# A change to a kernel

A Trainium2 kernel in Tile. Each change is traced through the code before it is run; then its result is given, and at the end why.

## The inputs

From the reference program:

~~~python
D_MODEL = 2048
BATCH = 1
SEQ = 256
DEPTH = 1
CHUNK = 64
N_META = 16
Q_BLOCK = 128
EPS = 1e-6
D_SSM = D_MODEL // 2
SSM_GROUP = 16
N_SSM_GROUPS = D_SSM // SSM_GROUP
SSM_STATE = 64
DT_MIN = 1e-3
DT_MAX = 1e-1
MLA_HEADS = 8
QK_NOPE = 128
QK_ROPE = 64
V_HEAD = 128
Q_LORA = 512
KV_LORA = 256
D_ATTN = MLA_HEADS * V_HEAD
ROPE_BASE = 10000.0
D_MIX = D_SSM + D_ATTN
D_IN = D_SSM + Q_LORA + KV_LORA + QK_ROPE
D_FF = 5504
CONV_W = 3
kernel_name = "hybrid_s5_mla_convffn_block"
_first_inputs = setup_inputs
_narrow_inputs = setup_inputs
~~~

The reference program's inputs, by name, type and shape:

~~~text
x: float32 [1, 256, 2048]
meta_tokens: float32 [16, 2048]
mix_norm: float32 [1, 2048]
w_in: float32 [1, 2048, 1856]
lam_re: float32 [1, 64, 64]
lam_im: float32 [1, 64, 64]
log_dt: float32 [1, 64]
b_re: float32 [1, 64, 64, 16]
b_im: float32 [1, 64, 64, 16]
c_re: float32 [1, 64, 16, 64]
c_im: float32 [1, 64, 16, 64]
d_skip: float32 [1, 1024]
w_glu: float32 [1, 1024, 1024]
b_glu: float32 [1, 1024]
q_a_norm: float32 [1, 512]
w_q_b: float32 [1, 512, 1536]
kv_a_norm: float32 [1, 256]
w_kv_b: float32 [1, 256, 2048]
out_norm_ssm: float32 [1, 1024]
out_norm_attn: float32 [1, 1024]
w_out: float32 [1, 2048, 2048]
ffn_norm: float32 [1, 2048]
w_up: float32 [1, 2048, 11008]
conv_w: float32 [1, 3, 5504]
conv_b: float32 [1, 5504]
w_down: float32 [1, 5504, 2048]
final_norm: float32 [2048]
~~~

## The kernel

This version passes the check below. Parts that the changes do not touch are left out, as marked.

~~~python
import math
import numpy as np
import concourse.bass as bass
import concourse.tile as tile
from concourse import mybir
from concourse.masks import make_identity
F32 = mybir.dt.float32
F32R = mybir.dt.float32r
BF16 = mybir.dt.bfloat16
I32 = mybir.dt.int32
AF = mybir.ActivationFunctionType
ALU = mybir.AluOpType
AX = mybir.AxisListType
PSUM = bass.MemoryType.PSUM
P = 128
RAW_BUFS = 4
SPLIT_BUFS = 3
D = 2048
KT = D // P
SEQ = 256
META = 16
L = SEQ + META
T0 = META - 2
TG = L - T0
DS = 1024
ST = DS // P
QL = 512
KVL = 256
H = 8
NOPE = 128
ROPE = 64
VH = 128
FF = 5504
FT = FF // P
EPS = 1e-6
SCALE = 1.0 / math.sqrt(NOPE + ROPE)
NEG = -1.0e30
G = 64
C = 16
NQ = G // 2
Q = 4
NJ = L // Q
VEC = {}
# ... lines 44 to 48 left out
NV = _o
TWO_PI_A = 6.28125
TWO_PI_B = float((np.array([2 * math.pi - TWO_PI_A], np.float32).view(np.uint32) & np.uint32(0xFFFFF000)).view(np.float32)[0])
TWO_PI_C = float(np.float32(2 * math.pi - TWO_PI_A - TWO_PI_B))
MAGIC = 12582912.0
LN2_A = 0.693359375
LN2_B = math.log(2.0) - LN2_A
CB = 8
class Stream:
    def __init__(self, nc, pool, src):
        self.nc, self.pool, self.src = nc, pool, src
        self.total = src.shape[0]
        self.loaded, self.split, self.left, self.n, self.first = [], [], [], 0, True
        self.done, self.half = 0, 28
    def load(self):
        n = self.n
        self.n += 1
        raw = self.pool.tile([P, CB, P], F32, name=f"raw{n}", tag="raw", bufs=RAW_BUFS)
        for i in range(2 if n == 0 else 1):
            part = slice(4 * i, 4 * i + 4) if n == 0 else slice(0, CB)
            dma = self.nc.sync.dma_start(out=raw[:, part].rearrange("p a b -> p (a b)"),
                                         in_=self.src[n][:, part.start * P:part.stop * P])
            self.last = dma.ins
        self.loaded.append(raw)
    def ahead(self, n):
        nc = self.nc
        while len(self.split) < n:
# ... lines 76 to 80 left out
            wh = self.pool.tile([P, CB, P], F32R, name="wh", tag="wh", bufs=SPLIT_BUFS)
            wl = self.pool.tile([P, CB, P], F32R, name="wl", tag="wl", bufs=SPLIT_BUFS)
# ... lines 83 to 97 left out
    def chunk(self):
        self.ahead(1)
        self.done += 1
        return self.split.pop(0)
    def blocks(self, n):
        k = 0
        while k < n:
            if not self.left:
                wh, wl = self.chunk()
                self.left = [(wh[:, i], wl[:, i]) for i in range(CB)]
                self.ahead(self.look)
            m = min(len(self.left), n - k)
            part, self.left = self.left[:m], self.left[m:]
            yield k, part
            k += m
            self.tick(0.33 * m)
    def gemm(self, ps, xs, start=True, stop=True):
        pe, n = self.nc.tensor, len(xs)
        for k, part in self.blocks(n):
            for i, (wh, wl) in enumerate(part):
                xh, xl = xs[k + i]
                pe.matmul(ps, lhsT=wh, rhs=xh, start=start and k + i == 0, stop=False)
                pe.matmul(ps, lhsT=wh, rhs=xl, start=False, stop=False)
            for i, (wh, wl) in enumerate(part):
                pe.matmul(ps, lhsT=wl, rhs=xs[k + i][0], start=False, stop=stop and k + i == n - 1)
    def gemm_half(self, ps, xs):
        pe = self.nc.tensor
        assert self.done == self.half and not self.left
        both = self.chunk()
        self.ahead(self.look)
        for k, x in enumerate(xs):
            for i, x_ in enumerate(x):
                pe.matmul(ps, lhsT=both[k // CB][:, k % CB], rhs=x_,
                          start=k + i == 0, stop=k + i == len(xs))
            self.tick(0.23)
    def gemm_wide(self, ps, xs):
        pe, n = self.nc.tensor, len(xs)
        def heads(k, part):
            for i, (wh, wl) in enumerate(part):
                pe.matmul(ps, lhsT=wh, rhs=xs[k + i], start=k + i == 0, stop=k + i == n - 1)
        def tails(k, part):
            for i, (wh, wl) in enumerate(part):
                pe.matmul(ps[:, 0], lhsT=wl, rhs=xs[k + i][:, 0], start=False, stop=False)
        for k, part in self.blocks(n):
            for f in (heads, tails) if k == 0 else (tails, heads):
                f(k, part)
def body(tc, nc, A, out, dbg=None):
    from contextlib import ExitStack, nullcontext
    v, s, pe, gp = nc.vector, nc.scalar, nc.tensor, nc.gpsimd
    def dump(name, ap):
        if dbg and name in dbg:
            nc.sync.dma_start(out=dbg[name], in_=ap)
    with ExitStack() as top:
        const = top.enter_context(tc.tile_pool(name="const", bufs=1))
        wpool = top.enter_context(tc.tile_pool(name="wpool", bufs=1))
        pmm = top.enter_context(tc.tile_pool(name="pmm", bufs=1, space=PSUM))
        W = Stream(nc, wpool, A["w_stream"])
        def ps_mm(name):
            return pmm.tile([P, 512], F32, name=name, tag="mm", bufs=2)
        def ps_ax(name, tag="sc"):
            return pmm.tile([P, 512], F32, name=name, tag=tag, bufs=2)
        vec = const.tile([P, NV], F32, name="vec")
        hT = const.tile([P, KT, L], F32, name="hT")
        prm = const.tile([P, 3, NQ], F32, name="prm")
        Bp = const.tile([P, 2, NQ, C], F32, name="Bp", tag="Bp")
        Cp = const.tile([P, 2, NQ, C], F32, name="Cp")
        dsk = const.tile([P, NQ], F32, name="dsk")
        rot = const.tile([P, 2, L], F32, name="rot")
        own = const.tile([32, 2], F32, name="own")
        def load(dst, src):
            nc.sync.dma_start(out=dst, in_=src)
        def load_h(k0, k1):
            load(hT[:, k0:k1, :], A["hT"][:, k0:k1, :])
# ... lines 171 to 182 left out
        W.load()
        def col(name, k):
            o = VEC[name] + k
            return vec[:, o:o + 1]
        ones = const.tile([P, P], F32, name="ones")
        v.memset(ones, 1.0)
        wm = ps_ax("warm")
        for _ in range(11):
            pe.matmul(wm[:, 0:P], lhsT=ones, rhs=ones, start=True, stop=True)
        ident = const.tile([P, P], F32, name="ident")
        make_identity(nc, ident)
        mq = const.tile([1, P], BF16, name="mq")
        gp.memset(mq, 0.0)
        gp.memset(mq[:, 0:64], 1.0)
        mneg = const.tile([1, 64], BF16, name="mneg")
        gp.memset(mneg, NEG)
        chains = []
        def tick(us):
            for c in list(chains):
                c[1] -= us
                while c[1] <= 0 and c in chains:
                    more = next(c[0], None)
                    if more is None:
                        chains.remove(c)
                    else:
                        c[1] += more
        def start(chain, us=0.0):
            chains.append([chain, us])
        def drain():
            while chains:
                tick(1.0)
        W.tick, W.look = tick, 0
        def rstd_cols(acc, n, width, nt, name, by_root=False):
# ... lines 216 to 220 left out
            def tiny(i, dt=F32):
                return const.tile([P, 4], dt, name=f"{i}_{name}", tag=f"rs_{i}", bufs=2)[0:nt, 0:nb]
# ... lines 223 to 238 left out
        def rstd(acc, n, width, nt, name, got, wait=5.0, urgent=False):
            r = const.tile([P, L], F32, name=f"r_{name}", tag="rs_r", bufs=2)[:, :width]
            got.append(r)
            with tc.high_priority() if urgent else nullcontext():
                y = rstd_cols(acc, n, width, nt, name)
            yield wait
            with tc.high_priority() if urgent else nullcontext():
                ps = ps_ax(f"pb_{name}")
                for b in range(width // nt):
                    pe.matmul(ps[:, b * nt:(b + 1) * nt], lhsT=y[:, b:b + 1].to_broadcast([nt, P]),
                              rhs=ident[0:nt, 0:nt], start=True, stop=True)
                s.copy(out=r, in_=ps[:, :width])
        def preload(func, after):
            d = const.tile([1, 1], F32, name="tbl", tag="tbl")
            s.activation(out=d, in_=after, func=func)
        def square_add(acc, x, width, first, eng=v):
            sq = const.tile([P, L], F32, name="sq", tag="sq", bufs=2)[:, :width]
            s.activation(out=acc if first else sq, in_=x, func=AF.Square)
            if not first:
                eng.tensor_tensor(out=acc, in0=acc, in1=sq, op=ALU.add)
        MUL, ADD, SUB = ALU.mult, ALU.add, ALU.subtract
        def tt(o, a, b, op):
            v.tensor_tensor(out=o, in0=a, in1=b, op=op)
        mix = top.enter_context(ExitStack())
        s5x = ExitStack()
        s5 = s5x.enter_context(tc.tile_pool(name="s5", bufs=1))
        att = mix.enter_context(tc.tile_pool(name="att", bufs=1, side="right"))
        hgx = ExitStack()
        hgp = hgx.enter_context(tc.tile_pool(name="hg", bufs=1, side="right"))
        hgh = hgp.tile([P, KT, L], F32R, name="hgh")
        hgl = hgp.tile([P, KT, L], F32R, name="hgl")
        u = s5.tile([P, ST, L], F32, name="u", tag="u_nat")
        u4 = s5.tile([P, NQ, NJ], F32, name="u4", tag="u4")
        acc = const.tile([P, L], F32, name="ss_h", tag="ss", bufs=2)
# ... lines 273 to 285 left out
        got = []
        start(rstd(acc, D, L, 68, "h", got, 10.0, True), 4.0)
        def z_tile(m, ps):
            c0 = T0 if 8 <= m < 12 else 0
            (W.gemm if m < 14 else W.gemm_half)(ps[:, :L - c0],
                                                [(hgh[:, k, c0:], hgl[:, k, c0:]) for k in range(KT)])
            return ps
        first.append(z_tile(4, ps_ax("pz4", "py")))
        for t_, src in ((Bp, "ssm_b"), (Cp, "ssm_c")):
# ... lines 295 to 300 left out
        load(own, A["own"])
        drain()
        r0 = got[0]
        def small(name):
            return s5.tile([P, NQ], F32, name=name)
        def exp_exact(o, x, tag):
# ... lines 307 to 316 left out
            ki = s5.tile([P, NQ], I32, name=f"ki{tag}")
# ... lines 318 to 325 left out
        n_, sn, cs = small("n_"), small("sn"), small("cs")
        v.tensor_scalar(out=n_, in0=ai, scalar1=1.0 / (2 * math.pi), scalar2=MAGIC, op0=MUL, op1=ADD)
        v.tensor_scalar(out=n_, in0=n_, scalar1=MAGIC, scalar2=None, op0=SUB)
        for c_ in (TWO_PI_A, TWO_PI_B, TWO_PI_C):
# ... lines 330 to 337 left out
        pw = s5.tile([P, 2, NQ, 5], F32, name="pw")
# ... lines 339 to 353 left out
        A4, A8, A16 = (s5.tile([P, 2, 2, NQ], F32, name=n) for n in ("A4", "A8", "A16"))
        gp.tensor_copy(out=A4[:, 0, 0], in_=pw[:, 0, :, 4])
        gp.tensor_copy(out=A4[:, 1, 0], in_=pw[:, 1, :, 4])
# ... lines 357 to 382 left out
        Bb = s5.tile([P, 2, NQ, C], F32, name="Bb")
        t1 = s5.tile([P, NQ, C], F32, name="t1", tag="T0")
# ... lines 385 to 393 left out
        dump("Bb", Bb)
        dump("pw", pw)
        Xs = [s5.tile([P, 4, 2, 4, 2, C], F32, name=f"X{i}", tag=f"xy{3 * i}") for i in range(2)]
        for X in Xs:
            gp.memset(X[0:64, :, :, :, 1, :], 0.0)
            gp.memset(X[64:128, :, :, :, 0, :], 0.0)
        S = s5.tile([P, NJ, 2, NQ], F32, name="S", tag="S")
        lins = [s5.tile([P, 2, 4, P], F32, name=f"lin{i}", tag=f"xy{i + 1}") for i in range(2)]
        def gtt(o, a, b, op):
            gp.tensor_tensor(out=o, in0=a, in1=b, op=op)
        def products(a, bb, qs, n, mul=gtt):
            ar_, ai_ = (x.unsqueeze(3).to_broadcast([P, 4, n, C]) for x in a)
            br_, bi_ = (bb[:, c_, qs].unsqueeze(2).to_broadcast([P, 4, n, C]) for c_ in range(2))
            w_ = "U" if mul is tt else "T"
            T = [s5.tile([P, 4, n, C], F32, name=w_, tag=f"{w_}{i}") for i in range(4)]
            mul(T[0], br_, ar_, MUL)
            mul(T[1], bi_, ai_, MUL)
            mul(T[2], br_, ai_, MUL)
            mul(T[3], bi_, ar_, MUL)
            return T
        def ssm_spread(t0, n):
            for qd in range(4):
                for i in range(4):
                    src = u[32 * qd:32 * qd + 32, t0:t0 + n, i:L:Q]
                    dst = u4[32 * i:32 * i + 32, 4 * t0 + qd:4 * (t0 + n):4, :]
                    if (qd + i) % 2:
                        v.tensor_copy(out=dst, in_=src)
                    else:
                        s.copy(out=dst, in_=src)
        def ssm_in(b):
            qs = slice(4 * b, 4 * b + 4)
            f, X = (tt if b % 2 else gtt), Xs[b % 2]
            T = products([pw[:, c_, qs, 3::-1] for c_ in range(2)], Bb, qs, 4, f)
            for g2 in range(2):
                h_ = slice(64 * g2, 64 * g2 + 64)
                f(X[h_, :, 0, :, g2, :], T[0][h_], T[1][h_], SUB)
                f(X[h_, :, 1, :, g2, :], T[2][h_], T[3][h_], ADD)
            lin = lins[b % 2]
            for c_ in range(2):
                pt = ps_ax(f"ptx{b}_{c_}", "pt")
                for q in range(4):
                    pe.transpose(pt[:, q * P:(q + 1) * P], X[:, q, c_].rearrange("p i g c -> p (i g c)"), ident)
                s.copy(out=lin[:, c_].rearrange("p q n -> p (q n)"), in_=pt)
            for c_ in range(2):
                ps = ps_ax(f"psin{b}_{c_}", "py")
                for q in range(4):
                    pe.matmul(ps[:, q * NJ:(q + 1) * NJ], lhsT=lin[:, c_, q, :], rhs=u4[:, 4 * b + q, :],
                              start=True, stop=True)
                s.copy(out=S[:, :, c_, qs].rearrange("p j q -> p q j"),
                       in_=ps[:, :4 * NJ].rearrange("p (q j) -> p q j", q=4))
            R = s5.tile([P, 2, NJ // 2, 2, 4], F32, name="R", tag=f"Yd{b % 2}")
            for step, a_ in ((2, A4), (4, A8)):
                n = NJ // step
                T = [R[:, r, :n] for r in range(2)]
                to = S[:, step - 1::step, :, qs]
                for r in range(2):
                    f(T[r], S[:, step // 2 - 1::step, :, qs],
                      a_[:, r, :, qs].unsqueeze(1).to_broadcast([P, n, 2, 4]), MUL)
                f(to, to, T[0], ADD)
                f(to, to, T[1][:, :, ::-1], ADD)
        def rotate(dst, src, c0, w_):
            sw = att.tile([P, L], F32, name="sw", tag="sw", bufs=2)[:, :w_]
            for blk in range(4):
                a_, b_ = 32 * blk, 32 * (blk ^ 1)
                s.copy(out=sw[b_:b_ + 32], in_=src[a_:a_ + 32])
            tt(sw, sw, rot[:, 1, c0:c0 + w_], MUL)
            tt(dst, src, rot[:, 0, c0:c0 + w_], MUL)
            tt(dst, dst, sw, ADD)
        def norm_split(acc, src, n, width, feat, gname, hi, lo, tag, pace=0.0):
            got = []
            yield from rstd(acc, feat, width, 68 if width == L else 86, tag, got)
            r_ = got[0]
            for k in range(n):
                with tc.issue_after(W.last_lo) if pace else nullcontext():
                    v.scalar_tensor_tensor(out=src[:, k], in0=src[:, k], scalar=col(gname, k), in1=r_,
                                           op0=MUL, op1=MUL)
                s.copy(out=hi[:, k], in_=src[:, k])
                tt(lo[:, k], src[:, k], hi[:, k].bitcast(F32), SUB)
                if pace:
                    yield pace
        def new_acc(tag, width):
            return const.tile([P, L], F32, name=f"ss_{tag}", tag="ss", bufs=2)[:, :width]
        W.look = SPLIT_BUFS - 1
        qa = att.tile([P, 4, TG], F32, name="qa", tag="qa")
        kva = att.tile([P, 2, L], F32, name="kva", tag="kva")
        kr = att.tile([P, L], F32, name="kr")
        qahl = att.tile([P, 2, 4, TG], F32R, name="qahl", tag="yb")
        qah, qal = qahl[:, 0], qahl[:, 1]
        kvhl = att.tile([P, 2, 2, L], F32R, name="kvhl", tag="kvhl")
        kvh, kvl = kvhl[:, 0], kvhl[:, 1]
        for m in range(15):
# ... lines 485 to 488 left out
            tt(dst, ps[:, :w_], r0[:, c0:], MUL)
            if m == 14:
                sw = att.tile([P, L], F32, name="sw", tag="sw", bufs=2)
# ... lines 492 to 503 left out
            if m in (3, 5, 7):
                ssm_spread(*{3: (0, 4), 5: (4, 2), 7: (6, 2)}[m])
            for b in {6: (0,), 7: (1, 2), 8: (3, 4), 9: (5, 6), 10: (7,)}.get(m, ()):
                ssm_in(b)
        dump("u", u)
        dump("qa", qa)
        dump("kva", kva)
        dump("S", S)
        hgx.close()
        late = mix.enter_context(tc.tile_pool(name="late", bufs=1, side="right", reuse_waits="tile"))
        krt = late.tile([P, L], F32, name="krt", tag="p_", bufs=2)
        rotate(krt, kr, 0, L)
        krr = att.tile([P, 2, L], F32, name="krr", tag="kva")
# ... lines 517 to 519 left out
        def ps_any(i):
            return ps_ax("pqkv", ("pt", "py")[i // 2 % 2]) if i // 2 % 3 else ps_mm("pqkv")
        qn = late.tile([P, H, TG], F32, name="qn", tag="n1")
        qr = att.tile([P, 4, TG], F32, name="qr", tag="qa")
        kn = late.tile([P, H, L], F32, name="kn", tag="n2")
# ... lines 525 to 540 left out
        pm = late.tile([2, H, META], F32, name="pm")
        mx8 = late.tile([2, H], F32, name="mx8")
# ... lines 543 to 550 left out
        KB = ((0, 72), (72, 72), (144, 128))
        V = late.tile([P, 3, H * VH], F32, name="V", tag="V")
        for b, (t0, n) in enumerate(KB):
# ... lines 554 to 562 left out
        dump("qn", qn)
        dump("qr", qr)
        dump("kn", kn)
        dump("krr", krt)
        dump("V0", V[0:72, 0])
        Yall = [s5.tile([P, 2, 4, 2, 5, C], F32, name=f"Yall{i}", tag=f"xy{i}") for i in range(4)]
        for b in range(8):
            qs = slice(4 * b, 4 * b + 4)
            Yb = Yall[b // 2][:, b % 2]
            T = products([pw[:, c_, qs, :] for c_ in range(2)], Cp, qs, 5)
            gtt(Yb[:, :, 0], T[0], T[1], ADD)
            gtt(Yb[:, :, 1], T[3], T[2], SUB)
        yb = att.tile([P, H, TG], F32, name="yb", tag="yb")
        pmz = att.tile([2, H, P], F32, name="pmz", tag="kvhl")
        gp.memset(pmz, 0.0)
        tt(pmz[:, :, 0:META], pm, mx8.unsqueeze(2).to_broadcast([2, H, META]), MUL)
        BL = ((0, 144, 80, 2), (144, 272, 208, 130))
        prob, pTs, pys = {}, {}, {}
        def scores(h):
# ... lines 582 to 587 left out
            st = late.tile([P, 3, 2], F32, name="st", tag="st", bufs=3)
            p_ = late.tile([P, 416], F32, name="p_", tag="p_", bufs=2)
# ... lines 590 to 603 left out
        def turn(h):
            p_ = prob.pop(h)
            pt1, py = ps_ax(f"pt{h}", "pt"), ps_ax(f"py{h}", "py")
            for kb in range(2):
                for b in range(2):
                    pe.transpose(pt1[0:72, 256 * kb + P * b:256 * kb + P * b + P],
                                 p_[:, BL[b][0] + 72 * kb:BL[b][0] + 72 * kb + 72], ident)
            pe.transpose(py[:, 382:510], p_[:, 288:416], ident)
            pe.matmul(py[:, 510:512], lhsT=pmz[:, h, :], rhs=ident[0:2, 0:2], start=True, stop=True)
            pT = late.tile([P, 642], F32, name="pT", tag="pT", bufs=2)
            s.copy(out=pT[0:72, 130:642], in_=pt1[0:72])
            v.tensor_copy(out=pT[:, 0:130], in_=py[:, 382:512])
            pTs[h], pys[h] = pT, py
        def values(h):
            pT, py = pTs.pop(h), pys.pop(h)
            hs = slice(h * VH, (h + 1) * VH)
            pe.matmul(py[:, 0:TG], lhsT=V[0:72, 0, hs], rhs=pT[0:72, P:P + TG], start=True, stop=False)
            pe.matmul(py[:, 2:TG], lhsT=V[0:72, 1, hs], rhs=pT[0:72, P + TG:], start=False, stop=False)
            pe.matmul(py[:, P + 2:TG], lhsT=V[:, 2, hs], rhs=pT[:, 0:P], start=False, stop=True)
            s.copy(out=yb[:, h], in_=py[:, 0:TG])
            square_add(yacc, yb[:, h], TG, h == 0)
            if h == H - 1:
                preload(AF.Gelu_apprx_tanh, yb[0:1, h, 0:1])
# ... lines 627 to 634 left out
        dump("yb", yb)
        ybh = late.tile([P, H, TG], F32R, name="ybh", tag="n1")
        ybl = late.tile([P, H, TG], F32R, name="ybl", tag="n2")
        start(norm_split(yacc, yb, H, TG, DS, "oattn", ybh, ybl, "yb", 1.5), 3.0)
        def fill(mul, tag, lo, hi, step, a_):
            n, h_ = len(range(lo, hi, step)), step // 2
            T = [s5.tile([P, 4, 2, NQ], F32, name="T", tag=f"{tag}{i}")[:, :n] for i in range(2)]
            E = S[:, lo:hi:step]
            for r in range(2):
                mul(T[r], S[:, lo - h_:hi - h_:step], a_[:, r].unsqueeze(1).to_broadcast([P, n, 2, NQ]), MUL)
            mul(E, E, T[0], ADD)
            mul(E, E, T[1][:, :, ::-1], ADD)
        fill(gtt, "T", 2, 3, 2, A4)
        for n in range(1, NJ // 4):
            j = 4 * n + 3
            pr_ = s5.tile([P, 2, 2, NQ], F32, name="pr_", tag="pr_", bufs=2)
# ... lines 651 to 656 left out
        dump("Hs", S)
        y4 = s5.tile([P, NQ, NJ], F32, name="y4", tag="u_nat")
        for b in range(8):
            qs = slice(4 * b, 4 * b + 4)
            tt(y4[:, qs], u4[:, qs], dsk[:, qs].unsqueeze(2).to_broadcast([P, 4, NJ]), MUL)
        Yd = [s5.tile([P, 4, 2, 4, 2, C], F32, name=f"Yd{i}", tag=f"Yd{i}") for i in range(2)]
        lit = s5.tile([P, 2, 4, P], F32, name="lit")
        BB = const.tile([P, 2, 4, 2, 2, C], F32, name="BB", tag="Bp")
        for i in range(2):
            gp.memset(Yd[i][0:64, :, :, :, 1, :], 0.0)
            gp.memset(Yd[i][64:128, :, :, :, 0, :], 0.0)
        gp.memset(BB[0:64, :, :, :, 1, :], 0.0)
        gp.memset(BB[64:128, :, :, :, 0, :], 0.0)
        gp.memset(lit, 0.0)
        g = late.tile([P, ST, L], F32, name="g", tag="V")
        def kernel_block(b):
            qs = slice(4 * b, 4 * b + 4)
            Yb, Yo, li, Bd = Yall[b // 2][:, b % 2], Yd[b % 2], lit[:, b % 2], BB[:, b % 2]
            for g2 in range(2):
                h_ = slice(64 * g2, 64 * g2 + 64)
                for c_ in range(2):
                    gp.tensor_copy(out=Bd[h_, :, c_, g2, :], in_=Bb[h_, c_, qs, :])
                    s.copy(out=Yo[h_, :, c_, :, g2, :], in_=Yb[h_, :, c_, 1:5])
            pk = ps_ax(f"pki{b}", "pt")
            for q in range(4):
                for c_ in range(2):
                    pe.matmul(pk[0:32, q * 64:(q + 1) * 64], lhsT=Bd[:, q, c_].rearrange("p g c -> p (g c)"),
                              rhs=Yb[:, q, c_, 0:4].rearrange("p k c -> p (k c)"), start=c_ == 0, stop=c_ == 1)
            v.tensor_tensor(out=li[0:32].rearrange("p q (k g c) -> p (q k) g c", k=4, g=2),
                            in0=pk[0:32, 0:256].rearrange("p (q c) -> p q c", c=C).unsqueeze(2)
                            .to_broadcast([32, 16, 2, C]),
                            in1=own.unsqueeze(1).unsqueeze(3).to_broadcast([32, 16, 2, C]), op=MUL)
            for i in range(1, 4):
                (s.copy, v.tensor_copy, v.tensor_copy)[i - 1](
                    out=li[32 * i:32 * i + 32, :, 32 * i:], in_=li[0:32, :, :P - 32 * i])
        def ssm_out(b):
            qs = slice(4 * b, 4 * b + 4)
            Yo, li = Yd[b % 2], lit[:, b % 2]
            py = ps_ax(f"pyo{b}", "py")
            for q in range(4):
                o_ = py[:, q * NJ:(q + 1) * NJ]
                pe.matmul(o_, lhsT=li[:, q, :], rhs=u4[:, 4 * b + q, :], start=True, stop=False)
                for c_ in range(2):
                    pe.matmul(o_[:, 1:], lhsT=Yo[:, q, c_].rearrange("p i g c -> p (i g c)"),
                              rhs=S[:, 0:NJ - 1, c_, 4 * b + q], start=False, stop=c_ == 1)
            tt(y4[:, qs, :], y4[:, qs, :], py[:, :4 * NJ].rearrange("p (q j) -> p q j", q=4), ADD)
            s.activation(out=y4[:, qs, :], in_=y4[:, qs, :], func=AF.Gelu_apprx_tanh)
        def gather(t0, n):
            for qd in range(4):
                for i in range(4):
                    src = y4[32 * i:32 * i + 32, 4 * t0 + qd:4 * (t0 + n):4, :]
                    dst = g[32 * qd:32 * qd + 32, t0:t0 + n, i:L:Q]
                    if (qd + i) % 2:
                        v.tensor_copy(out=dst, in_=src)
                    else:
                        s.copy(out=dst, in_=src)
        def gelu_split():
            for t0 in range(0, ST, 4):
                gather(t0, 4)
                yield 1.0
            for k in range(ST):
                s.copy(out=ghl[:, 0, k], in_=g[:, k, T0:])
                tt(ghl[:, 1, k], g[:, k, T0:], ghl[:, 0, k].bitcast(F32), SUB)
                yield 0.6
        kernel_block(0)
        for b in range(8):
            if b < 7:
                kernel_block(b + 1)
            tick(3.4)
            ssm_out(b)
        dump("y4", y4)
        preload(AF.Sigmoid, y4[0:1, NQ - 1, NJ - 1:NJ])
        ghl = s5.tile([P, 2, ST, TG], F32R, name="ghl", tag="S")
        start(gelu_split())
        def w_out(xh, xl, ds_, then=None):
            for d in ds_:
                ps = ps_mm("po")
                W.gemm(ps[:, :TG], [(xh[:, k], xl[:, k]) for k in range(8)])
                tt(hT[:, d, T0:], hT[:, d, T0:], ps[:, :TG], ADD)
                if then:
                    then(d)
        w_out(ybh, ybl, range(7))
        drain()
        ya = s5.tile([P, ST, TG], F32, name="ya", tag="u_nat")
        acc = new_acc("ya", TG)
        for m in range(ST):
            ps = ps_mm("pg")
            W.gemm(ps[:, :TG], [(ghl[:, 0, k], ghl[:, 1, k]) for k in range(8)])
            sg = late.tile([P, TG], F32, name="sg", tag="p_", bufs=2)
            s.activation(out=sg, in_=ps[:, :TG], func=AF.Sigmoid, bias=col("bglu", m))
            tt(ya[:, m], g[:, m, T0:], sg, MUL)
            if m == ST - 1:
                preload(AF.Silu, sg[0:1, 0:1])
            square_add(acc, ya[:, m], TG, m == 0)
        yah = att.tile([P, ST, TG], F32R, name="yah", tag="yb")
        yal = late.tile([P, ST, TG], F32R, name="yal", tag="V")
        start(norm_split(acc, ya, ST, TG, DS, "ossm", yah, yal, "ya", 1.2), 4.0)
# ... lines 754 to 757 left out
        up = upx.enter_context(tc.tile_pool(name="up", bufs=1, reuse_waits="tile"))
        h2 = up.tile([P, KT, 2, TG], F32R, name="h2")
        h2h, h2l = h2[:, :, 0], h2[:, :, 1]
        acc = const.tile([P, L], F32, name="ss_f", tag="ss", bufs=2)[:, :TG]
        def split_h2(k):
            s.activation(out=h2h[:, k], in_=hT[:, k, T0:], func=AF.Copy, scale=col("ffn", k))
            v.scalar_tensor_tensor(out=h2l[:, k], in0=hT[:, k, T0:], scalar=col("ffn", k),
                                   in1=h2h[:, k].bitcast(F32), op0=MUL, op1=SUB)
            square_add(acc, hT[:, k, T0:], TG, k == 0)
        w_out(yah, yal, range(16), split_h2)
        dump("h2", hT[:, :, T0:])
        mix.close()
        fp = top.enter_context(tc.tile_pool(name="ffn", bufs=1, side="right", reuse_waits="tile"))
        mm = fp.tile([P, FT, 2, SEQ], F32R, name="mm")
        got = []
        start(rstd(acc, D, TG, 86, "f", got), 3.0)
        for f in range(FT):
# ... lines 775 to 779 left out
            gt = up.tile([P, TG], F32, name="gt", tag="gt", bufs=2)
            tt(gt, psg, r2, MUL)
            cv = up.tile([P, SEQ], F32, name="cv", tag="cv", bufs=2)
# ... lines 783 to 788 left out
            vl = up.tile([P, SEQ], F32, name="vl", tag="vl", bufs=2)
# ... lines 790 to 796 left out
        acc = const.tile([P, L], F32, name="ss_o", tag="ss", bufs=2)[:, :SEQ]
# ... lines 798 to 812 left out
        with tc.tile_pool(name="res", bufs=1, reuse_waits="tile") as rp:
            for d4 in range(4):
                for tb in range(2):
# ... lines 816 to 819 left out
                    o = rp.tile([P, 512], F32, name="o", tag=f"o{d4}{tb}")
# ... lines 821 to 825 left out
def layout(x, meta_tokens, mix_norm, w_in, lam_re, lam_im, log_dt, b_re, b_im, c_re, c_im, d_skip, w_glu, b_glu,
# ... lines 827 to 829 left out
    A = {}
    h = np.concatenate([meta_tokens, x[0]], axis=0)
    A["hT"] = f(h.T.reshape(KT, P, L).transpose(1, 0, 2))
    def blocks(w, cols):
        w = w[:, cols]
        k, m = w.shape
        return w.reshape(k // P, P, m // P, P).transpose(2, 0, 1, 3).reshape(-1, P, P)
# ... lines 837 to 842 left out
    qn = (hd * 192 + ar(128)[None]).ravel()
    qr = (hd * 192 + 128 + ar(64)[None]).ravel()
# ... lines 845 to 857 left out
    def vc(a):
        return a.reshape(-1, P).T
# ... lines 860 to 863 left out
    def st(a):
        a = a.reshape((NQ, 2, 64) + a.shape[2:])
        return a.transpose((1, 2, 0) + tuple(range(3, a.ndim))).reshape((P, NQ) + a.shape[3:])
# ... lines 867 to 869 left out
    A["own"] = np.repeat(np.eye(2, dtype=np.float32), C, axis=0)
    A["ssm_d"] = f(np.tile(d_skip[0].reshape(NQ, 32).T, (4, 1)))
# ... lines 872 to 877 left out
def kernel(**inputs):
# ... lines 879 to 882 left out
    aps = {k: nc.dram_tensor(f"in_{k}", a.shape, mybir.dt.from_np(a.dtype), kind="ExternalInput").ap()
           for k, a in arrays.items()}
    o = nc.dram_tensor("out_dram", (SEQ, D), F32, kind="ExternalOutput").ap()
# ... lines 886 to 891 left out
~~~

## The check

Each version is built for the chip and then run in the instruction-level simulator with its race detector on. The run must end, and the outputs must be finite and agree with the reference within bounds. A version can fail by a data race, a semaphore race, a deadlock, NaN or inf, wrong values, a read of memory that it has not written, or a refusal by the build. The simulator fills memory that was never written with NaN and refuses most reads of bytes that still belong to an earlier tile. Tile gives a tile its slot at its first write; tiles of one tag take their slots in the order in which the code first writes them, while other ready work may be reordered; a deadlock over slots is found when the kernel is built. The race detector takes semaphore waits and drains, with what follows from them, as order. Queue order serves between TensorE's matmuls and transposes, except in the row-tile case below; on another engine it does not order a compute instruction's write after an earlier compute instruction's read, whatever the distance. It also counts as data races, when nothing orders them, two engines on one PSUM bank and 32-partition quadrant, reads included; two matmuls from different row tiles of one tiling mode into one bank and quadrant; and two Pool instructions in which different Q7 cores both read or both write the same 16 partitions, the cores being counted from each operand's start partition. A wait on an engine's compute instruction covers its earlier compute instructions. Most reads of SBUF or PSUM bytes last written under another tensor's name are refused, padding included.

## Change 1, to the kernel above

~~~diff
--- before.py
+++ after.py
@@ -40,6 +40,10 @@
 NQ = G // 2
 Q = 4
 NJ = L // Q
+NT = G // 4
+J0 = T0 // Q
+NS = NJ - J0
+TS = Q * NS
 VEC = {}
 _o = 0
 for _n, _w in (("mix", 16), ("ffn", 16), ("fin", 16), ("qa", 4), ("kva", 2), ("ossm", 8),
@@ -159,11 +163,10 @@
         vec = const.tile([P, NV], F32, name="vec")
         hT = const.tile([P, KT, L], F32, name="hT")
         prm = const.tile([P, 3, NQ], F32, name="prm")
-        Bp = const.tile([P, 2, NQ, C], F32, name="Bp", tag="Bp")
-        Cp = const.tile([P, 2, NQ, C], F32, name="Cp")
-        dsk = const.tile([P, NQ], F32, name="dsk")
+        BC = const.tile([P, 2, 2, NQ, C], F32, name="BC", tag="BC")
+        Bp, Cp = BC[:, 0], BC[:, 1]
+        dsk = const.tile([P, NT // 2, 2, C], F32, name="dsk")
         rot = const.tile([P, 2, L], F32, name="rot")
-        own = const.tile([32, 2], F32, name="own")
         def load(dst, src):
             nc.sync.dma_start(out=dst, in_=src)
         def load_h(k0, k1):
@@ -267,8 +270,8 @@
         hgp = hgx.enter_context(tc.tile_pool(name="hg", bufs=1, side="right"))
         hgh = hgp.tile([P, KT, L], F32R, name="hgh")
         hgl = hgp.tile([P, KT, L], F32R, name="hgl")
-        u = s5.tile([P, ST, L], F32, name="u", tag="u_nat")
-        u4 = s5.tile([P, NQ, NJ], F32, name="u4", tag="u4")
+        u = s5.tile([P, ST, Q, NJ], F32, name="u", tag="u_nat")
+        u4 = s5.tile([P, NT, 2, NJ], F32, name="u4", tag="u4")
         acc = const.tile([P, L], F32, name="ss_h", tag="ss", bufs=2)
         first = [ps_mm("pz0"), ps_mm("pz1"), ps_ax("pz2", "pt"), ps_ax("pz3", "pt")]
         for kq in range(4):
@@ -298,7 +301,6 @@
         load(vec[:, KT:], A["vecs"][:, KT:])
         load(dsk, A["ssm_d"])
         load(rot, A["rot"])
-        load(own, A["own"])
         drain()
         r0 = got[0]
         def small(name):
@@ -391,14 +393,11 @@
         tt(t1, Bp[:, 0], cib, MUL)
         tt(Bb[:, 1], Bb[:, 1], t1, ADD)
         v.tensor_scalar(out=Cp[:, 1], in0=Cp[:, 1], scalar1=-1.0, scalar2=None, op0=MUL)
-        dump("Bb", Bb)
-        dump("pw", pw)
-        Xs = [s5.tile([P, 4, 2, 4, 2, C], F32, name=f"X{i}", tag=f"xy{3 * i}") for i in range(2)]
-        for X in Xs:
-            gp.memset(X[0:64, :, :, :, 1, :], 0.0)
-            gp.memset(X[64:128, :, :, :, 0, :], 0.0)
+        XL = s5.tile([P, 2, 2, 512], F32, name="XL", tag="xl")
+        X2 = XL[:, 0].rearrange("p b (t r s i c) -> p b t r s i c", t=2, r=2, s=2, i=Q)
+        R2 = s5.tile([P, 2, 2, NJ // 2, 2, 4], F32, name="R", tag="R")
+        lin2 = XL[:, 1].rearrange("p b (t r n) -> p b t r n", t=2, r=2)
         S = s5.tile([P, NJ, 2, NQ], F32, name="S", tag="S")
-        lins = [s5.tile([P, 2, 4, P], F32, name=f"lin{i}", tag=f"xy{i + 1}") for i in range(2)]
         def gtt(o, a, b, op):
             gp.tensor_tensor(out=o, in0=a, in1=b, op=op)
         def products(a, bb, qs, n, mul=gtt):
@@ -411,37 +410,40 @@
             mul(T[2], br_, ai_, MUL)
             mul(T[3], bi_, ar_, MUL)
             return T
-        def ssm_spread(t0, n):
-            for qd in range(4):
-                for i in range(4):
-                    src = u[32 * qd:32 * qd + 32, t0:t0 + n, i:L:Q]
-                    dst = u4[32 * i:32 * i + 32, 4 * t0 + qd:4 * (t0 + n):4, :]
-                    if (qd + i) % 2:
-                        v.tensor_copy(out=dst, in_=src)
-                    else:
-                        s.copy(out=dst, in_=src)
+        def ssm_spread():
+            for x in range(8):
+                t_lo, s2, g2 = x // 4, x // 2 % 2, x % 2
+                for i in range(Q):
+                    r = 64 * s2 + C * i
+                    load(u4[r:r + C, t_lo::2, g2, :], u[C * x:C * x + C, :, i, :])
         def ssm_in(b):
             qs = slice(4 * b, 4 * b + 4)
-            f, X = (tt if b % 2 else gtt), Xs[b % 2]
-            T = products([pw[:, c_, qs, 3::-1] for c_ in range(2)], Bb, qs, 4, f)
-            for g2 in range(2):
-                h_ = slice(64 * g2, 64 * g2 + 64)
-                f(X[h_, :, 0, :, g2, :], T[0][h_], T[1][h_], SUB)
-                f(X[h_, :, 1, :, g2, :], T[2][h_], T[3][h_], ADD)
-            lin = lins[b % 2]
-            for c_ in range(2):
-                pt = ps_ax(f"ptx{b}_{c_}", "pt")
-                for q in range(4):
-                    pe.transpose(pt[:, q * P:(q + 1) * P], X[:, q, c_].rearrange("p i g c -> p (i g c)"), ident)
-                s.copy(out=lin[:, c_].rearrange("p q n -> p (q n)"), in_=pt)
-            for c_ in range(2):
-                ps = ps_ax(f"psin{b}_{c_}", "py")
-                for q in range(4):
-                    pe.matmul(ps[:, q * NJ:(q + 1) * NJ], lhsT=lin[:, c_, q, :], rhs=u4[:, 4 * b + q, :],
-                              start=True, stop=True)
-                s.copy(out=S[:, :, c_, qs].rearrange("p j q -> p q j"),
-                       in_=ps[:, :4 * NJ].rearrange("p (q j) -> p q j", q=4))
-            R = s5.tile([P, 2, NJ // 2, 2, 4], F32, name="R", tag=f"Yd{b % 2}")
+            f, X = (tt if b % 2 else gtt), X2[:, b % 2]
+            T = products([pw[:, c_, qs, 4:0:-1] for c_ in range(2)], Bb, qs, 4, f)
+            T = [t_.rearrange("p (t s) i c -> p t s (i c)", s=2) for t_ in T]
+            Xv = X.rearrange("p t r s i c -> p t r s (i c)")
+            f(Xv[:, :, 0], T[0], T[1], SUB)
+            f(Xv[:, :, 1], T[2], T[3], ADD)
+            lin = lin2[:, b % 2]
+            pt = ps_ax(f"ptx{b}", "pt")
+            for t in range(2):
+                for c_ in range(2):
+                    o_ = P * (2 * t + c_)
+                    pe.transpose(pt[:, o_:o_ + P], X[:, t, c_].rearrange("p s i c -> p (s i c)"), ident)
+            s.copy(out=lin.rearrange("p t r n -> p (t r n)"), in_=pt)
+            ps = [ps_ax(f"psin{b}_{s2}", "py") for s2 in range(2)]
+            for t in range(2):
+                for c_ in range(2):
+                    o_ = NJ * (2 * t + c_)
+                    for s2 in range(2):
+                        for g2 in range(2):
+                            k_, n_ = slice(64 * s2, 64 * s2 + 64), slice(64 * g2, 64 * g2 + 64)
+                            pe.matmul(ps[s2][n_, o_:o_ + NJ], lhsT=lin[k_, t, c_, n_], rhs=u4[k_, 2 * b + t, g2, :],
+                                      start=True, stop=True)
+            for s2 in range(2):
+                s.copy(out=S[:, :, :, 4 * b + s2:4 * b + 4:2].rearrange("p j r t -> p t r j"),
+                       in_=ps[s2][:, :4 * NJ].rearrange("p (t r j) -> p t r j", t=2, r=2))
+            R = R2[:, b % 2]
             for step, a_ in ((2, A4), (4, A8)):
                 n = NJ // step
                 T = [R[:, r, :n] for r in range(2)]
@@ -461,7 +463,7 @@
             tt(dst, dst, sw, ADD)
         def norm_split(acc, src, n, width, feat, gname, hi, lo, tag, pace=0.0):
             got = []
-            yield from rstd(acc, feat, width, 68 if width == L else 86, tag, got)
+            yield from rstd(acc, feat, width, {L: 68, TG: 86, TS: 65}[width], tag, got)
             r_ = got[0]
             for k in range(n):
                 with tc.issue_after(W.last_lo) if pace else nullcontext():
@@ -486,7 +488,10 @@
             w_ = L - c0
             ps = first[m] if m < len(first) else z_tile(m, ps_mm(f"pz{m}"))
             dst = u[:, m] if m < 8 else qa[:, m - 8] if m < 12 else kva[:, m - 12] if m < 14 else kr
-            tt(dst, ps[:, :w_], r0[:, c0:], MUL)
+            if m < 8:
+                tt(dst, ps[:, :L].rearrange("p (j i) -> p i j", i=Q), r0.rearrange("p (j i) -> p i j", i=Q), MUL)
+            else:
+                tt(dst, ps[:, :w_], r0[:, c0:], MUL)
             if m == 14:
                 sw = att.tile([P, L], F32, name="sw", tag="sw", bufs=2)
                 for e in range(2):
@@ -501,14 +506,10 @@
                 start(norm_split(acc, qa, 4, TG, QL, "qa", qah, qal, "qa"), 4.0)
             if m == 13:
                 start(norm_split(acc, kva, 2, L, KVL, "kva", kvh, kvl, "kva"), 4.0)
-            if m in (3, 5, 7):
-                ssm_spread(*{3: (0, 4), 5: (4, 2), 7: (6, 2)}[m])
-            for b in {6: (0,), 7: (1, 2), 8: (3, 4), 9: (5, 6), 10: (7,)}.get(m, ()):
+            if m == 7:
+                ssm_spread()
+            for b in {8: (0,), 9: (1, 2), 10: (3, 4), 11: (5, 6), 12: (7,)}.get(m, ()):
                 ssm_in(b)
-        dump("u", u)
-        dump("qa", qa)
-        dump("kva", kva)
-        dump("S", S)
         hgx.close()
         late = mix.enter_context(tc.tile_pool(name="late", bufs=1, side="right", reuse_waits="tile"))
         krt = late.tile([P, L], F32, name="krt", tag="p_", bufs=2)
@@ -560,18 +561,41 @@
                     pe.matmul(ps[:n], lhsT=kvl[:, k, xs], rhs=wvf[k][0][:, cs_], start=False, stop=False)
                     pe.matmul(ps[:n], lhsT=kvh[:, k, xs], rhs=wvf[k][1][:, cs_], start=False, stop=k == 1)
                 s.copy(out=V[:n, b, cs_], in_=ps[:n])
-        dump("qn", qn)
-        dump("qr", qr)
-        dump("kn", kn)
-        dump("krr", krt)
-        dump("V0", V[0:72, 0])
-        Yall = [s5.tile([P, 2, 4, 2, 5, C], F32, name=f"Yall{i}", tag=f"xy{i}") for i in range(4)]
+        Y = s5.tile([P, NQ, 2, Q, C], F32, name="Y")
         for b in range(8):
             qs = slice(4 * b, 4 * b + 4)
-            Yb = Yall[b // 2][:, b % 2]
-            T = products([pw[:, c_, qs, :] for c_ in range(2)], Cp, qs, 5)
-            gtt(Yb[:, :, 0], T[0], T[1], ADD)
-            gtt(Yb[:, :, 1], T[3], T[2], SUB)
+            T = products([pw[:, c_, qs, 0:Q] for c_ in range(2)], Cp, qs, Q)
+            gtt(Y[:, qs, 0], T[0], T[1], ADD)
+            gtt(Y[:, qs, 1], T[3], T[2], SUB)
+        def kernel_blocks():
+            pk = [ps_ax(f"pk{g2}", "pt") for g2 in range(2)]
+            for t in range(NT):
+                for s2 in range(2):
+                    q, r = 2 * t + s2, 32 * (2 * (t % 2) + s2)
+                    for c_ in range(2):
+                        for g2 in range(2):
+                            k_ = slice(64 * g2, 64 * g2 + 64)
+                            pe.matmul(pk[g2][r:r + 32, 64 * (t // 2):64 * (t // 2) + 64],
+                                      lhsT=Bb[k_, c_, 2 * t:2 * t + 2, :].rearrange("p s c -> p (s c)"),
+                                      rhs=Y[k_, q, c_].rearrange("p k c -> p (k c)"), start=c_ == 0, stop=c_ == 1,
+                                      tile_position=(64 * g2, r))
+            ks = s5.tile([P, NT // 2, 2, Q * C], F32, name="ks", tag="R")
+            for g2 in range(2):
+                src = pk[g2].rearrange("p (t k) -> p t k", k=Q * C)
+                tt(ks[:, :, g2, 0:C], src[:, :, 0:C], dsk[:, :, g2], ADD)
+                s.copy(out=ks[:, :, g2, C:], in_=src[:, :, C:])
+            for t_lo in range(2):
+                gp.memset(li[t_lo], 0.0)
+                for s2 in range(2):
+                    r = 32 * (2 * t_lo + s2) + C * s2
+                    for i in range(Q):
+                        w_ = C * (Q - i)
+                        o_ = 64 * s2 + C * i
+                        load(li[t_lo][o_:o_ + C, :, :, o_:o_ + w_].rearrange("p t g n -> p (t g) n"),
+                             ks[r:r + C, :, :, 0:w_].rearrange("p t g n -> p (t g) n"))
+        li = [pool.tile([P, NT // 2, 2, P], F32, name=f"li{i}", tag=tag)
+              for i, (pool, tag) in enumerate(((s5, "xl"), (const, "BC")))]
+        kernel_blocks()
         yb = att.tile([P, H, TG], F32, name="yb", tag="yb")
         pmz = att.tile([2, H, P], F32, name="pmz", tag="kvhl")
         gp.memset(pmz, 0.0)
@@ -632,7 +656,6 @@
                 turn(h - 1)
             if h >= 2:
                 values(h - 2)
-        dump("yb", yb)
         ybh = late.tile([P, H, TG], F32R, name="ybh", tag="n1")
         ybl = late.tile([P, H, TG], F32R, name="ybl", tag="n2")
         start(norm_split(yacc, yb, H, TG, DS, "oattn", ybh, ybl, "yb", 1.5), 3.0)
@@ -654,103 +677,73 @@
             if n % 2 == 0:
                 fill(tt, "U", j - 6, j, 4, A8)
                 fill(*((tt, "U") if n == NJ // 4 - 1 else (gtt, "T")), j - 7, j, 2, A4)
-        dump("Hs", S)
-        y4 = s5.tile([P, NQ, NJ], F32, name="y4", tag="u_nat")
-        for b in range(8):
-            qs = slice(4 * b, 4 * b + 4)
-            tt(y4[:, qs], u4[:, qs], dsk[:, qs].unsqueeze(2).to_broadcast([P, 4, NJ]), MUL)
-        Yd = [s5.tile([P, 4, 2, 4, 2, C], F32, name=f"Yd{i}", tag=f"Yd{i}") for i in range(2)]
-        lit = s5.tile([P, 2, 4, P], F32, name="lit")
-        BB = const.tile([P, 2, 4, 2, 2, C], F32, name="BB", tag="Bp")
-        for i in range(2):
-            gp.memset(Yd[i][0:64, :, :, :, 1, :], 0.0)
-            gp.memset(Yd[i][64:128, :, :, :, 0, :], 0.0)
-        gp.memset(BB[0:64, :, :, :, 1, :], 0.0)
-        gp.memset(BB[64:128, :, :, :, 0, :], 0.0)
-        gp.memset(lit, 0.0)
-        g = late.tile([P, ST, L], F32, name="g", tag="V")
-        def kernel_block(b):
-            qs = slice(4 * b, 4 * b + 4)
-            Yb, Yo, li, Bd = Yall[b // 2][:, b % 2], Yd[b % 2], lit[:, b % 2], BB[:, b % 2]
+        y4 = s5.tile([P, NT, 2, NJ], F32, name="y4", tag="u_nat")
+        g = late.tile([P, ST, Q, NS], F32, name="g", tag="V")
+        def ssm_out(b):
+            py = [ps_ax(f"pyo{b}_{g2}", "py") for g2 in range(2)]
             for g2 in range(2):
-                h_ = slice(64 * g2, 64 * g2 + 64)
+                for n in range(4):
+                    t = 4 * b + n
+                    pe.matmul(py[g2][:, n * NJ:(n + 1) * NJ], lhsT=li[t % 2][:, t // 2, g2, :], rhs=u4[:, t, g2, :],
+                              start=n == 0, stop=False, skip_group_check=True)
+            for n in range(4):
                 for c_ in range(2):
-                    gp.tensor_copy(out=Bd[h_, :, c_, g2, :], in_=Bb[h_, c_, qs, :])
-                    s.copy(out=Yo[h_, :, c_, :, g2, :], in_=Yb[h_, :, c_, 1:5])
-            pk = ps_ax(f"pki{b}", "pt")
-            for q in range(4):
-                for c_ in range(2):
-                    pe.matmul(pk[0:32, q * 64:(q + 1) * 64], lhsT=Bd[:, q, c_].rearrange("p g c -> p (g c)"),
-                              rhs=Yb[:, q, c_, 0:4].rearrange("p k c -> p (k c)"), start=c_ == 0, stop=c_ == 1)
-            v.tensor_tensor(out=li[0:32].rearrange("p q (k g c) -> p (q k) g c", k=4, g=2),
-                            in0=pk[0:32, 0:256].rearrange("p (q c) -> p q c", c=C).unsqueeze(2)
-                            .to_broadcast([32, 16, 2, C]),
-                            in1=own.unsqueeze(1).unsqueeze(3).to_broadcast([32, 16, 2, C]), op=MUL)
-            for i in range(1, 4):
-                (s.copy, v.tensor_copy, v.tensor_copy)[i - 1](
-                    out=li[32 * i:32 * i + 32, :, 32 * i:], in_=li[0:32, :, :P - 32 * i])
-        def ssm_out(b):
-            qs = slice(4 * b, 4 * b + 4)
-            Yo, li = Yd[b % 2], lit[:, b % 2]
-            py = ps_ax(f"pyo{b}", "py")
-            for q in range(4):
-                o_ = py[:, q * NJ:(q + 1) * NJ]
-                pe.matmul(o_, lhsT=li[:, q, :], rhs=u4[:, 4 * b + q, :], start=True, stop=False)
-                for c_ in range(2):
-                    pe.matmul(o_[:, 1:], lhsT=Yo[:, q, c_].rearrange("p i g c -> p (i g c)"),
-                              rhs=S[:, 0:NJ - 1, c_, 4 * b + q], start=False, stop=c_ == 1)
-            tt(y4[:, qs, :], y4[:, qs, :], py[:, :4 * NJ].rearrange("p (q j) -> p q j", q=4), ADD)
-            s.activation(out=y4[:, qs, :], in_=y4[:, qs, :], func=AF.Gelu_apprx_tanh)
-        def gather(t0, n):
-            for qd in range(4):
-                for i in range(4):
-                    src = y4[32 * i:32 * i + 32, 4 * t0 + qd:4 * (t0 + n):4, :]
-                    dst = g[32 * qd:32 * qd + 32, t0:t0 + n, i:L:Q]
-                    if (qd + i) % 2:
-                        v.tensor_copy(out=dst, in_=src)
-                    else:
-                        s.copy(out=dst, in_=src)
+                    for s2 in range(2):
+                        q = 2 * (4 * b + n) + s2
+                        for g2 in range(2):
+                            k_ = slice(64 * g2, 64 * g2 + 64)
+                            pe.matmul(py[g2][64 * s2:64 * s2 + 64, n * NJ + 1:(n + 1) * NJ],
+                                      lhsT=Y[k_, q, c_].rearrange("p k c -> p (k c)"), rhs=S[k_, 0:NJ - 1, c_, q],
+                                      start=False, stop=n == 3 and c_ == 1, skip_group_check=True)
+            for g2 in range(2):
+                s.activation(out=y4[:, 4 * b:4 * b + 4, g2, :],
+                             in_=py[g2][:, :4 * NJ].rearrange("p (t j) -> p t j", t=4), func=AF.Gelu_apprx_tanh)
+        def gather():
+            for x in range(8):
+                t_lo, s2, g2 = x // 4, x // 2 % 2, x % 2
+                for i in range(Q):
+                    r = 64 * s2 + C * i
+                    load(g[C * x:C * x + C, :, i, :], y4[r:r + C, t_lo::2, g2, J0:])
         def gelu_split():
-            for t0 in range(0, ST, 4):
-                gather(t0, 4)
-                yield 1.0
             for k in range(ST):
-                s.copy(out=ghl[:, 0, k], in_=g[:, k, T0:])
-                tt(ghl[:, 1, k], g[:, k, T0:], ghl[:, 0, k].bitcast(F32), SUB)
+                s.copy(out=ghl[:, 0, k], in_=g[:, k].rearrange("p i j -> p (i j)"))
+                tt(ghl[:, 1, k], g[:, k].rearrange("p i j -> p (i j)"), ghl[:, 0, k].bitcast(F32), SUB)
                 yield 0.6
-        kernel_block(0)
-        for b in range(8):
-            if b < 7:
-                kernel_block(b + 1)
-            tick(3.4)
+        for b in range(4):
+            tick(6.8)
             ssm_out(b)
-        dump("y4", y4)
-        preload(AF.Sigmoid, y4[0:1, NQ - 1, NJ - 1:NJ])
-        ghl = s5.tile([P, 2, ST, TG], F32R, name="ghl", tag="S")
-        start(gelu_split())
+        gather()
+        preload(AF.Sigmoid, y4[0:1, NT - 1, 1, NJ - 1:NJ])
+        ghl = s5.tile([P, 2, ST, TS], F32R, name="ghl", tag="S")
+        start(gelu_split(), 8.0)
         def w_out(xh, xl, ds_, then=None):
             for d in ds_:
                 ps = ps_mm("po")
-                W.gemm(ps[:, :TG], [(xh[:, k], xl[:, k]) for k in range(8)])
-                tt(hT[:, d, T0:], hT[:, d, T0:], ps[:, :TG], ADD)
+                w_ = xh.shape[-1]
+                W.gemm(ps[:, :w_], [(xh[:, k], xl[:, k]) for k in range(8)])
+                if w_ == TG:
+                    tt(hT[:, d, T0:], hT[:, d, T0:], ps[:, :TG], ADD)
+                else:
+                    o_ = hT[:, d, Q * J0:].rearrange("p (j i) -> p i j", i=Q)
+                    tt(o_, o_, ps[:, :TS].rearrange("p (i j) -> p i j", i=Q), ADD)
                 if then:
                     then(d)
         w_out(ybh, ybl, range(7))
         drain()
-        ya = s5.tile([P, ST, TG], F32, name="ya", tag="u_nat")
-        acc = new_acc("ya", TG)
+        ya = s5.tile([P, ST, TS], F32, name="ya", tag="u_nat")
+        acc = new_acc("ya", TS)
         for m in range(ST):
             ps = ps_mm("pg")
-            W.gemm(ps[:, :TG], [(ghl[:, 0, k], ghl[:, 1, k]) for k in range(8)])
-            sg = late.tile([P, TG], F32, name="sg", tag="p_", bufs=2)
-            s.activation(out=sg, in_=ps[:, :TG], func=AF.Sigmoid, bias=col("bglu", m))
-            tt(ya[:, m], g[:, m, T0:], sg, MUL)
+            W.gemm(ps[:, :TS], [(ghl[:, 0, k], ghl[:, 1, k]) for k in range(8)])
+            sg = late.tile([P, TS], F32, name="sg", tag="p_", bufs=2)
+            s.activation(out=sg, in_=ps[:, :TS], func=AF.Sigmoid, bias=col("bglu", m))
+            tt(ya[:, m], g[:, m].rearrange("p i j -> p (i j)"), sg, MUL)
             if m == ST - 1:
                 preload(AF.Silu, sg[0:1, 0:1])
-            square_add(acc, ya[:, m], TG, m == 0)
-        yah = att.tile([P, ST, TG], F32R, name="yah", tag="yb")
-        yal = late.tile([P, ST, TG], F32R, name="yal", tag="V")
-        start(norm_split(acc, ya, ST, TG, DS, "ossm", yah, yal, "ya", 1.2), 4.0)
+            square_add(acc, ya[:, m], TS, m == 0)
+        yah = att.tile([P, ST, TS], F32R, name="yah", tag="yb")
+        yal = late.tile([P, ST, TS], F32R, name="yal", tag="V")
+        start(norm_split(acc, ya, ST, TS, DS, "ossm", yah, yal, "ya", 1.2), 4.0)
         w_out(ybh, ybl, range(7, 16))
         assert not chains
         s5x.close()
@@ -765,7 +758,6 @@
                                    in1=h2h[:, k].bitcast(F32), op0=MUL, op1=SUB)
             square_add(acc, hT[:, k, T0:], TG, k == 0)
         w_out(yah, yal, range(16), split_h2)
-        dump("h2", hT[:, :, T0:])
         mix.close()
         fp = top.enter_context(tc.tile_pool(name="ffn", bufs=1, side="right", reuse_waits="tile"))
         mm = fp.tile([P, FT, 2, SEQ], F32R, name="mm")
@@ -867,8 +859,12 @@
     A["ssm_lam"] = f(np.stack([st(lam_re[0]), st(lam_im[0]), st(np.repeat(log_dt[0][:, None], 64, axis=1))], axis=1))
     A["ssm_b"] = f(np.stack([st(b_re[0]), st(b_im[0])], axis=1))
     A["ssm_c"] = f(np.stack([st(c_re[0].transpose(0, 2, 1)), st(c_im[0].transpose(0, 2, 1))], axis=1))
-    A["own"] = np.repeat(np.eye(2, dtype=np.float32), C, axis=0)
-    A["ssm_d"] = f(np.tile(d_skip[0].reshape(NQ, 32).T, (4, 1)))
+    d = d_skip[0].reshape(NT // 2, 2, 2, 2, C)
+    dm = np.zeros((2, 2, 2, C, NT // 2, 2, C), np.float32)
+    for c in range(C):
+        for s2 in range(2):
+            dm[:, s2, s2, c, :, :, c] = d[:, :, s2, :, c].transpose(1, 0, 2)
+    A["ssm_d"] = f(dm.reshape(P, NT // 2, 2, C))
     pos = np.arange(L, dtype=np.float32)
     inv = (1.0 / (np.float32(10000.0) ** (np.arange(0, ROPE, 2, dtype=np.float32) / np.float32(ROPE)))).astype(np.float32)
     ang = (inv[:, None] * pos[None, :]).astype(np.float64)
~~~

### Trace

1. Hunks in order.
 - Constants: NT=16, J0=14//4=3, NS=65, TS=260.
 - Const pool: Bp and Cp become halves of BC (2048 floats), dsk grows to 256 floats, own goes.
 - u becomes [P,8,4,68] and u4 becomes [P,16,2,68].
 - XL (tag xl) holds X and lin; R2 gets tag R.
 - ssm_spread becomes 32 DMAs.
 - ssm_in is rewritten with 64-row matmuls into two py banks.
 - norm_split accepts width 260. The u write is permuted and the ssm_in schedule moves to m=8..12.
 - Y, kernel_blocks (pk in pt banks), ks (tag R) and li (tags xl, BC) are new.
 - y4, g, ssm_out, gather, gelu_split, ghl, w_out, ya, sg, yah and yal are re-laid. The host builds a new ssm_d. Dumps go.

2. Index map of u. Channel m*128+p lies in group 8m+x, with x=p//16. The group is also 4t+2s2+g2, and with t=2m+t_lo this gives x=4t_lo+2s2+g2, exactly `t_lo, s2, g2 = x // 4, x // 2 % 2, x % 2`. For x=0,i=0 the copy goes u[0:16,:,0,:] to u4[0:16,0::2,0,:], both [16,8,68]. For x=5,i=2, r=32 and t_lo=1. For x=7,i=3, r=64+48=112, ending at 128. The 32 copies cover 8 row blocks × 4 (t_lo,g2), so all of u4 is written. Both sides step partitions in dim 0 only.

3. Who writes u first? `ps[:, :L].rearrange("p (j i) -> p i j", i=Q)` has 68*4=272 columns, and r0 has the same view. The spread is coded at m=7, after u[:,7], and ssm_in(0) at m=8. Tile adds the DMA waits.

4. ssm_in, b=0. Powers `4:0:-1` are 4,3,2,1, all inside pw's five. X holds 2*2*2*4*16=512 floats, one quarter of XL; lin takes the same amount in the other half. Transposes give lin rows (s,i,c) and columns (g2,state). Four transposes fill columns 0..511 of pt. Output ps[s2][64*g2..] takes lhsT=lin[64*s2.., 64*g2..] and u4[k_,2b+t,g2]: K=64, M=64, N=68, at most 272 columns. `S[:, :, :, 4*b+s2:4*b+4:2]` is q=4b+s2+2t, as wanted. For b=7, t=1, u4 index 15 is the last.

5. Do two row tiles meet in one bank? Row tile 64*s2 writes only ps[s2], and the py tag has two banks, so each bank sees one row tile. The next b reuses a bank only after its copy to S. Column tiles sharing a bank write disjoint partitions. Each start clears flags, not data, and each group is a single matmul. No race here.

6. Is the shifted recurrence right? The state now carries A^(4-i)B u, one extra factor of A, while the output side uses A^i from `pw[:, c_, qs, 0:Q]` instead of powers 1..4. The product is A^(i+4-i'), equal to the old A^(i+1)·A^(3-i'). The transitions A4, A8 are linear, so they are unaffected.

7. kernel_blocks. For t=0,s2=0: r=0, columns 0:64. For t=7,s2=1: r=96, columns 192:256. For t=15,s2=1: r=96, columns 448:512. The union is every quadrant and column of both pk banks, so the full-bank read sees only written data. Row tile 64*g2 goes to pk[g2] only. K=64 at 64*g2 and M=32 at r agree with tile_position. Start at c_=0 clears one quadrant of the bank, and c_=1 follows with only the other bank between, so no open group is lost. The vector and scalar reads of one pk bank are serialised by the framework's bank tracking.

8. Diagonal selection. M rows are (s,c); the valid half for s2 is r+16*s2, which the load uses. Host dsk partition t_lo*64+s2*32+s2*16+c equals that row, with c_out=c on the diagonal, added at lag 0 only. For i=0, w_=64 columns from 64*s2; for i=3, w_=16 from 64*s2+48, rows the same. Thus input i reaches outputs i..3. Views "(t g)" merge: strides 128/64 in ks and 256/128 in li. The rest of li is memset earlier, and the memset-to-DMA order is tracked.

9. Slots. li[0] is 8*2*128=2048 floats, as is XL; li[1] equals BC. X/lin readers end at ssm_in(7); Bp is consumed into Bb and Cp into Y before `kernel_blocks()`. ks has 1024 floats against R's 1088. ghl 4160 fits S's 4352; y4 and ya fit u_nat; g and yal 2080 fit V's 3072. yah grows tag yb by 64 bytes.

10. Pool instructions: removed half-partition memsets and writes at 64 leave starts at 0, so cores match. li memsets span all partitions.

11. ssm_out. Start only at n=0 clears the bank's bits across all quadrants. The Trainium skill's PSUM page says later flagless matmuls overwrite where bits are clear, so n=1..3 overwrite, then the Y products add at columns n*68+1 onward. `skip_group_check=True` covers the open region. In py[g2] the 64-row mode has only row tile 64*g2; the li matmuls are full-array, another mode. Products per bank reach columns 0:272 before the Gelu read.

12. gather and widths. g[16x..,:,i,:] takes y4[..., 3:], 65 blocks, tokens 12..271, mirroring the spread map. w_out adds `hT[:, d, Q*J0:]` as (i j) against ps (i j), matching order. Tokens 12 and 13 gain a partial residual, but later reads begin at T0=14. 65*4=260 for rstd, and nb=4 fits the [P,4] scratch. The three width keys 272, 258, 260 are distinct. Interior lines of rstd_cols are left out.

13. Chains. 4*6.8=27.2 equals 8*3.4, and the yb split's last write is due at 3+5+7*1.5=18.5, before w_out reads ybh. gelu_split is drained before ghl is read. The ya chain needs about 19 of 9*8*0.33=23.8, so the assert holds. New SP DMAs depend only on earlier code, so no wait cycle forms.

14. Space. In s5, xy0..3 (20480 B), Yd (8192) and lit (4096) go, while XL 8192, R 4352 and Y 16384 come: net −3840, and T1..T3 shrink too. Const grows 864 B. In the FFN phase: const about 38.4 kB, wpool 40960, up 39232, mm 88064, near 206.7 kB against the about 208 KiB usable by default. The hidden tags leave this inexact, but the growth is small.

15. Weighing: no certain or schedule-dependent fault emerged. The riskiest new access is the row-tiled accumulation into py/pk/ps banks. It is closed by indexing each bank by the row tile (`ps[s2]`, `pk[g2]`, `py[g2]`). Residual risk sits in the builder's acceptance of 64×32 tiles and the SBUF total. The forecast is a pass.

Verdict before the run: it passes the check (chance of passing: 83 in 100).

### Result

The version passed the check. It also gave the right result on a Trainium2 chip.

## Why change 1 passed

A near version read memory that it had not written, or went out of bounds:

~~~text
RuntimeError: Attempt to read data for sbuf tensor ybh_2707 (id: 337) accessed memory that's potentially conflicting with
  - qn_1756 (line 523, 
~~~

From that version to this one:

~~~diff
--- before.py
+++ after.py
@@ -711,5 +711,5 @@
                 yield 0.6
         for b in range(4):
-            tick(3.4)
+            tick(6.8)
             ssm_out(b)
         gather()
~~~

The easiest place to break was the pacing of the `yb` chain. `start(norm_split(yacc, yb, H, TG, DS, "oattn", ybh, ybl, "yb", 1.5), 3.0)` emits nothing until `tick` has used up its delays. `rstd` runs at 3.0, slice k=0 is written at 3.0+5.0=8.0, and k=7 at 8.0+7*1.5=18.5. `w_out(ybh, ybl, range(7))` is coded before `drain()`, so the loop over `b` must supply that time. The change halves its trips from 8 to 4, and `tick(6.8)` keeps the total at 27.2.

The near version had `tick(3.4)`, 13.6 in all. On the printed ticks that emits k=0 to 3 (8.0, 9.5, 11.0, 12.5); k=4 is due at 14.0. `gemm` ticks only after a part's matmuls, so with a full chunk of 8 it reads `ybh[:, 4]` onward before any write is traced. Tile orders a read after writes already in the code, and here there were none. `ybh` and `qn` share tag `n1`, and the message names exactly that pair: a read of `ybh` finding bytes last written as `qn`. It does not name the slice; k=4 is likely the first. The rule comes from the code (`tick` and generator order) and the stated check on stale bytes. The passing run and the chip result agree with this.

The trace in hindsight. Step 13 decided it: "4*6.8=27.2 equals 8*3.4", set against the last write at 3+5+7*1.5=18.5. Recounted, both hold. The ya chain also fits: its last write is at 4+5+7*1.2=17.4, it ends at 18.6, and 9*8*0.33=23.76 is available.

Step 15 named the row-tiled PSUM banks as the riskiest access; the near version failed at the pacing that step 13 had closed.

The result settles the doubts about the builder accepting the 64×32 tiles and about SBUF space. Step 12 left the interior of `rstd_cols` open, and the const total in step 14 rested on partly hidden sizes.

To carry over. When a change alters the trip count of a loop whose `tick` calls drive a deferred generator, recompute the total ticked time against the generator's last write, and check that it comes before the first coded read of what the generator writes.
